# A change to a kernel

A Trainium2 kernel in raw Bass. Each change is traced through the code before it is run; then its result is given, and at the end why.

## The inputs

From the reference program:

~~~python
D_MODEL = 1024
BATCH = 1
SEQ = 256
DEPTH = 1
GRID_W = 64
CTX_LEN = 256
RMS_EPS = 1e-6
SHORT_CONV = 3
D_HYENA = 512
HYENA_ORDER = 2
HYENA_EMB_BANDS = 16
HYENA_EMB_DIM = 1 + 2 * HYENA_EMB_BANDS
HYENA_FILTER_HIDDEN = 64
HYENA_DECAY_TARGET = 1e-2
HYENA_MIN_DECAY = math.log(HYENA_DECAY_TARGET) / 1.5
HYENA_MAX_DECAY = math.log(HYENA_DECAY_TARGET) / 0.3
MLSTM_HEADS = 4
MLSTM_HEAD_DIM = 128
D_MLSTM = MLSTM_HEADS * MLSTM_HEAD_DIM
MLSTM_CHUNK = 128
N_BRANCHES = 2
HY_COLS = (HYENA_ORDER + 1) * D_HYENA
ML_COLS = 4 * D_MLSTM
GATE_COLS = 4 * MLSTM_HEADS
MERGE_COLS = N_BRANCHES * D_MODEL
ML_START = HY_COLS
GATE_START = ML_START + ML_COLS
MERGE_START = GATE_START + GATE_COLS
D_IN_PROJ = MERGE_START + MERGE_COLS
N_EXPERTS = 16
EC_CAPACITY_FACTOR = 2
D_FF_EXPERT = 2 * D_MODEL
DEPTH_2 = 2
HEAD_DIM = 64
ATTN_GROUPS = ((128, 1), (512, 4), (2048, 16))
N_GROUPS = len(ATTN_GROUPS)
HEADS_PER_GROUP = 6
N_ATTN_HEADS = N_GROUPS * HEADS_PER_GROUP
def setup_inputs(seed=0):
    out = dict(first_inputs(seed))
    for name, value in second_inputs(seed + 1).items():
        if name != "x":
            out[name + "_2"] = value
    return out
def setup_inputs(seed=0):
    import zlib
    import numpy as np
    out = dict(_drawn_inputs(seed))
    spreads = {}
    factors = {'b_ada': 3.164,
     'norm_mix_g': 8.0,
     'norm_ffn_g': 38.953,
     'hy_f_b1': 8.0,
     'hy_f_w2': 2.803,
     'hy_f_b2': 7.081,
     'hy_f_w3': 2.897,
     'ml_norm_g': 64.0,
     'rel_bias_2': 8.0,
     'b_in_2': 8.0,
     'ctx': 8.0,
     'c_ctx': 8.0,
     'b_in': 4.856,
     'ml_conv': 8.0,
     'w_branch_ml': 2.889,
     'final_norm_g': 2.704}
    for name, (base, spread) in spreads.items():
        noise = np.random.default_rng([zlib.crc32(name.encode()), seed]).standard_normal(out[name].shape)
        drawn = base * np.exp(spread * noise) if base else spread * noise
        out[name] = __import__('jax').numpy.asarray(drawn.astype(out[name].dtype))
    for name, factor in factors.items():
        out[name] = (out[name] * factor).astype(out[name].dtype)
    return out
~~~

## The kernel

This version passes the check below. Parts that the changes do not touch are left out, as marked.

~~~python
from contextlib import ExitStack
import numpy as np
import concourse.bass as bass
from concourse import mybir
F32 = mybir.dt.float32
F32R = mybir.dt.float32r
ACT = mybir.ActivationFunctionType
ALU = mybir.AluOpType
AX = mybir.AxisListType
P = 128
T = 256
D = 1024
# ... lines 13 to 22 left out
HYC = 512
# ... lines 24 to 29 left out
AH, AD, NG = 18, 64, 3
# ... lines 31 to 37 left out
LN_EPS = 1e-5
NEG = -1e30
C_ADA, C_NMIX, C_NFFN, C_BIN, C_BMERGE = 0, 48, 56, 64, 92
# ... lines 41 to 48 left out
        self.first, self.engine, self.count, self.per = {}, [], [], {"A": 0, "V": 0}
    def add(self, name, n, engines="V"):
        self.first[name] = len(self.engine)
        for i in range(n):
            e = engines[i % len(engines)]
            self.per[e] += 1
            self.engine.append(e)
            self.count.append(self.per[e])
# ... lines 57 to 65 left out
        self.count[u] = self.count[v] - 1
    def at(self, name, i=0):
        return self.first[name] + i
# ... lines 69 to 119 left out
def plan_units():
    u = Units()
    u.add("pack_b", 1)
# ... lines 123 to 143 stand in the diff
    u.add("mgT", 1)
# ... lines 145 to 202 left out
def kernel_program(nc, a, k, out):
    U = plan_units()
    with ExitStack() as ctx:
        def sb(name, cols, rows=P):
            return ctx.enter_context(nc.sbuf_tensor(name + "_sb", [rows, cols], F32))
        def sem(name):
            return ctx.enter_context(nc.semaphore(name))
        bank = [ctx.enter_context(nc.psum_tensor(f"bank{i}", [P, 512], F32)) for i in range(8)]
        arena_r = {}
        with ExitStack() as places:
            def part_tensor(name, cols):
                return places.enter_context(nc.sbuf_tensor(name + "_parts", [P, cols], F32R))
# ... lines 215 to 232 left out
        def region(off, *dims):
            n = int(np.prod(dims))
            v = arena[:, off:off + n]
            if len(dims) == 2:
                return v.rearrange("p (a b) -> p a b", a=dims[0])
            if len(dims) == 3:
                return v.rearrange("p (a b c) -> p a b c", a=dims[0], b=dims[1])
            if len(dims) == 4:
                return v.rearrange("p (a b c d) -> p a b c d", a=dims[0], b=dims[1], c=dims[2])
            return v
# ... lines 243 to 247 left out
        ones = sb("ones", P)
        filtK = region(0, 2, 2, 2, 512)
        filt = region(4096, 2, 2, 2, 512)
        gates = region(4096, 16, T)
# ... lines 252 to 258 stand in the diff
        ctxn = region(13312, 2, D)
        xn = region(15376, 2, D)
# ... lines 261 to 271 left out
        tri = region(23592, 2, 2, T)
# ... lines 273 to 282 stand in the diff
        Utmp = region(25640, 4, 512)
# ... lines 284 to 351 left out
        skipb = arena[0:1, 22336:23360]
# ... lines 353 to 357 left out
        cst = sb("cst", 8)
        mcols = sb("mcols", 48 + 16)
        w_gate = sb("w_gate", KD * 16)
        b_rows = sb("b_rows", 512 + 16)
# ... lines 362 to 364 left out
        soft = (sm[:, 56:64], sm[:, 112:120])
# ... lines 366 to 372 stand in the diff
        G4 = gl[:, 0:64].rearrange("p (s k h) -> p s k h", s=4, k=4)
# ... lines 374 to 377 left out
        pack_ac_loads = [
# ... lines 379 to 389 stand in the diff
            (tri.rearrange("p a b c -> p (a b c)"), k["tri"]), (sel4[:], k["sel4"]),
            (w_gate[:].rearrange("p (k c) -> p k c", k=KD),
             a["w_in"][0].rearrange("(k p) c -> p k c", p=P)[:, :, GATE0:MERGE0]),
# ... lines 393 to 400 stand in the diff
            freed_dve rel_saved rel_ready moe_landed xn2_ready x1_ready aff_ready rank_ready sel_ready
# ... lines 402 to 431 left out
        def in_slots(c0, *last):
            first = len(slots)
# ... lines 434 to 442 left out
        S_V = len(slots)
# ... lines 444 to 482 left out
        def add_half(key, src, unit, part=False):
# ... lines 484 to 496 left out
        for l in range(DEPTH_2):
            w2 = a["w_in_2"][l]
# ... lines 499 to 550 left out
        def wait_emptied(eng, name, n=None):
            last = {}
            i0 = U.first[name]
            total = n
            if total is None:
                later = [f for f in U.first.values() if f > i0]
                total = (min(later) if later else len(U.engine)) - i0
            for u in range(i0, i0 + total):
                last[U.engine[u]] = max(U.count[u], last.get(U.engine[u], 0))
            for e, v in last.items():
                eng.wait_ge(freed[e], v)
        block = ctx.enter_context(nc.Block())
        @block.sync
        def _(sp):
# ... lines 565 to 581 left out
            sp.dma_start(ident[:], k["ident"]).then_inc(s["pack_b_landed"], 16)
            sp.dma_start(colB[0:80], a["pack_b"]).then_inc(s["pack_b_landed"], 16)
            for n, (parts, last) in enumerate(slots):
                if n >= RING:
                    if n == S_OUT:
                        sp.wait_ge(s["unit_done"], U.at("bc5", 1) + 1)
                        for h in range(2):
                            sp.dma_start(part(N_PRE + h, 0, arena),
                                         by_k(a["w_out"][0])[:, 4 * h:4 * h + 4, 512:D]).then_inc(s["out_landed"], 16)
                    if n in (RING, RING + 2):
                        sp.wait_ge(s["slab_used"], (n - RING) // 2 + 1)
                    else:
                        sp.wait_ge(s["unit_done"], slots[n - RING][1] + 1)
                if n == S_KC:
                    (off, size), src = parts[0]
                    dst = ring[:, (n % RING) * SLOT + off:(n % RING) * SLOT + off + size]
                    sp.dma_start(dst.rearrange("p (k c) -> p k c", k=src.shape[1]), src).then_inc(s["key_landed"], 16)
# ... lines 599 to 607 stand in the diff
            sp.wait_ge(s["unit_done"], U.at("uf1", 3) + 1)
# ... lines 609 to 612 left out
            sp.wait_ge(s["unit_done"], U.at("brh1") + 1)
            expert_load(0, 0, place_of(0))
            sp.wait_ge(s["unit_done"], U.at("brh3") + 1)
# ... lines 616 to 619 left out
            sp.wait_ge(s["unit_done"], U.at("out1", 1) + 1)
            for j in (5, 6):
                expert_load(0, j, place_of(j))
            sp.wait_ge(s["unit_done"], U.at("out1.last") + 1)
            for j in (7, 8, 9):
                expert_load(0, j, place_of(j))
            sp.wait_ge(s["unit_done"], U.at("route") + 1)
# ... lines 627 to 637 left out
            for n, (src, _, _, _) in enumerate(halves):
# ... lines 639 to 642 left out
                else:
                    sp.wait_ge(s["unit_done"], halves[n - RING][2] + 1)
# ... lines 645 to 677 left out
        def _(pool):
            g = nc.gpsimd
            g.memset(sTad, 0.0)
            g.memset(ones[:], 1.0)
            g.memset(cst[:, 0:1], EPS)
            g.memset(cst[:, 1:2], 1.0).then_inc(s["cst_set"], 1)
            g.memset(cst[:, 2:3], LN_EPS).then_inc(s["cst_set"], 1)
            for dst, src in pack_ac_loads:
# ... lines 686 to 692 stand in the diff
            g.memset(vc[:, :, :, 128:129], 1.0).then_inc(s["vaug_ones"], 1)
            def low_parts(m0, m1):
                for m in range(m0, m1):
                    n = split_slots[m]
                    pool.wait_ge(s["pre_hi"], m + 1)
# ... lines 698 to 701 left out
                    ins.then_inc(s["pre_lo"], 1)
            in_mixer = split_slots.index(S_BR)
            low_parts(0, in_mixer)
            pool.wait_ge(s["unit_done"], U.at("num3.1") + 1)
# ... lines 706 to 710 left out
            for n in range(len(halves)):
                pool.wait_ge(s["hi_ready"], n + 1)
                low, high = half(n, ring_r)
                if n == 1:
                    for q in range(4):
                        g.tensor_tensor(low[:, q], half(n)[0][:, q], high[:, q].bitcast(F32), ALU.subtract).then_inc(s["first_lo"], 1)
# ... lines 717 to 719 left out
                g.tensor_tensor(low, half(n)[0], high.bitcast(F32), ALU.subtract).then_inc(s["lo_ready"], 1)
        @block.scalar
        def _(act):
            A = nc.scalar
            chain = [0]
            def link(ins):
                chain[0] += 1
                ins.then_inc(s["act_step"], 1)
                act.wait_ge(s["act_step"], chain[0])
            def take(name, i=0):
                u = U.at(name, i)
                assert U.engine[u] == "A", name
                act.wait_ge(s["unit_done"], u + 1)
                return bank[u % 8]
            def give(ins):
                ins.then_inc(s["freed_act"], 1)
# ... lines 736 to 755 stand in the diff
                    act.wait_ge(s["unit_done"], U.at(f"adacol{batch - 1}", 3 if batch > 1 else 0) + 1)
                give(A.copy(adarows[batch][:, i], b[:]))
            root(1, sm[:, 8:10], sm[:, 4:6])
# ... lines 759 to 766 stand in the diff
                assert split_slots[m] == n
                cast[0] += 1
                if n < N_PRE:
                    arrived(act, n)
                else:
                    act.wait_ge(s["out_landed"], 32)
                A.copy(part(n, 1), part(n, 0, ring if n < N_PRE else arena)).then_inc(s["pre_hi"], 1)
            def modulate(name, dst3, g0, src, sh0=0):
                act.wait_ge(s["m_ready"], 2)
                for i in range(4):
                    if U.engine[U.at(name, i)] == "A":
                        b = take(name, i)
                        for j in range(2):
                            d = 2 * i + j
                            ins = A.activation(dst3[:, d], b[:, j * T:(j + 1) * T], ACT.Identity,
                                               scale=gcol[:, g0 + d:g0 + d + 1], bias=adaT[:, sh0 + d, src:src + 1])
                        give(ins)
            wait_emptied(act, "hx")
            act.wait_ge(s["m_ready"], 1)
# ... lines 786 to 791 stand in the diff
            act.wait_ge(s["ctx_var"], 1)
            A.activation(sm[:, 10:12], sm[:, 6:8], ACT.Sqrt).then_inc(s["ctx_sqrt"], 1)
            def raw(name, n, tile0, k, second=None):
                for i in range(n):
# ... lines 796 to 800 left out
                    for j in range(2):
                        c = C_BIN + tile0 + 2 * i + j
                        ins = A.activation(praw[:, (k + i) % 4, j], b[:, j * T:(j + 1) * T], ACT.Identity,
                                           bias=colA[:, c:c + 1])
# ... lines 805 to 809 left out
            act.wait_ge(s["x_split"], 1)
# ... lines 811 to 828 stand in the diff
            silu_conv(2, kcT[:, 0:2])
            silu_conv(3, kcT[:, 2:4])
            high_part(S_Q)
            high_part(S_Q + 1)
# ... lines 833 to 835 left out
            A.activation(gl[:, 96:128], gl[:, 96:128], ACT.Ln, bias=cst[:, 1:2]).then_inc(s["softplus_l"], 1)
# ... lines 837 to 843 left out
            for d in range(2):
                ins = A.activation(rw(5)[:, d * T:(d + 1) * T], rw(1)[:, d * T:(d + 1) * T], ACT.Exp,
                                   bias=rsm[:, 2 + d:3 + d])
# ... lines 847 to 852 left out
            for d in range(2):
                A.activation(rw(0)[:, d * T:(d + 1) * T], rw(4)[:, d * T:(d + 1) * T], ACT.Exp, scale=-1.0,
                             bias=rsm[:, 4 + d:5 + d])
# ... lines 856 to 873 left out
            def merge_gates(name, n, g0):
                for i in range(n):
                    b = take(name, i)
                    for j in range(2):
                        m = g0 + 2 * i + j
                        ins = A.activation(gates[:, m], b[:, j * T:(j + 1) * T], ACT.Sigmoid,
                                           bias=colA[:, C_BMERGE + m:C_BMERGE + m + 1])
# ... lines 881 to 884 left out
            for h in range(HEADS):
# ... lines 886 to 889 left out
                for t in range(2):
# ... lines 891 to 893 left out
                    for d in range(2):
                        c = 16 + (d * 2 + t) * 4 + h
                        ins = A.activation(tmpB[:, t, d], b[:, d * 129:(d + 1) * 129], ACT.Identity,
                                           scale=mcols[:, c:c + 1])
# ... lines 898 to 949 left out
            def result_root(t):
                act.wait_ge(s["var_ready"], 4 + t)
                A.activation(sm[:, 8 + t:9 + t], sm[:, 4 + t:5 + t], ACT.Sqrt,
                             bias=cst[:, 0:1]).then_inc(s["sqrt_ready"], 1)
# ... lines 954 to 961 left out
            def set_aside(name, i, c=None):
                high_parts(halves_by(name, 2 * i + 1) + AHEAD)
                for j in range(2):
# ... lines 965 to 969 left out
                    A.activation(spare[:, n % 3], bank[u % 8][:, T:2 * T], ACT.Identity,
                                 bias=0.0 if c is None else colC[:, c + j:c + j + 1]).then_inc(s["spared"], 1)
# ... lines 972 to 986 left out
            def norm_root(t):
                nroot[0] += 1
                act.wait_ge(s["var_ready"], nroot[0])
                A.activation(sm[:, 8 + t:9 + t], sm[:, 25 + 2 * t:26 + 2 * t], ACT.Sqrt,
                             bias=cst[:, 2:3]).then_inc(s["sqrt_ready"], 1)
# ... lines 992 to 1000 left out
            for l in range(DEPTH_2):
# ... lines 1002 to 1044 left out
                for i in range(8):
                    b = take_folded(f"gr{l}.{i}", 0, l * P + E_GG + 2 * i)
                    if i >= 2:
                        act.wait_ge(s["freed_dve"], U.count[U.at(f"yrT{l}.{i - 2}")])
# ... lines 1049 to 1058 left out
                for i in range(2, NF // 2):
                    b = take_folded(f"ffg{l}.{i}")
                    if i < 4:
                        act.wait_ge(s["freed_dve"], U.count[U.at(f"ffun{l}", i - 2)])
                    else:
                        act.wait_ge(s["freed_dve"], U.count[U.at(f"ffu{l}.{i - 2}")])
# ... lines 1065 to 1070 left out
        def _(dve):
            V = nc.vector
            chain = [0]
            def link(ins):
                chain[0] += 1
                ins.then_inc(s["dve_step"], 1)
                dve.wait_ge(s["dve_step"], chain[0])
            def take(name, i=0):
                u = U.at(name, i)
                assert U.engine[u] == "V", name
                dve.wait_ge(s["unit_done"], u + 1)
                return bank[u % 8]
            def give(ins):
                ins.then_inc(s["freed_dve"], 1)
            def tt(o, i0, i1, op=ALU.mult):
                return V.tensor_tensor(o, i0, i1, op)
            def stt(o, i0, sc, i1, op0, op1):
                return V.scalar_tensor_tensor(o, i0, sc, i1, op0, op1)
# ... lines 1089 to 1109 stand in the diff
            V.tensor_copy(colA[:, 0:108], b[:, 0:108])
# ... lines 1111 to 1118 stand in the diff
            def mean_square(src3, t0, n):
                for t in range(n):
                    for h in range(2):
# ... lines 1122 to 1133 stand in the diff
                    dve.wait_ge(s["unit_done"], U.at(f"adacol{batch - 1}", 3 if batch > 1 else 0) + 1)
# ... lines 1135 to 1141 left out
            dve.wait_ge(s["x_landed"], 16)
            mean_square(x3, 0, 2)
# ... lines 1144 to 1164 stand in the diff
                    b = take(f"adacol{batch}", i)[:].rearrange("p (c g s) -> p c s g", c=4, g=4)[:, :, 0:2]
                    give(V.tensor_reduce(adaT[:, c0 + 4 * i:c0 + 4 * i + 4], b, AX.X, ALU.add))
                dve.wait_ge(s["freed_dve"], U.count[U.at(f"adacol{batch}", 3)])
                link(tt(adaT[:, c0:c0 + 16], adaT[:, c0:c0 + 16], colA[:, c0:c0 + 16].unsqueeze(2).broadcast_to([P, 16, 2]), ALU.add))
            def make_diag(chunk, dst, signal):
                for d in range(8):
                    ins = V.tensor_scalar(dst[:, d], ident[:], adaT[:, 8 * chunk + d, 0:1], None, ALU.mult)
                ins.then_inc(signal, 1)
            def gains(g0, j, r0, gc):
                link(stt(gcol[:, g0:g0 + 8], adaT[:, r0:r0 + 8, j], 1.0, colA[:, gc:gc + 8], ALU.add, ALU.mult))
            b = take("adacol0")[:].rearrange("p (c n r) -> p n c r", c=4, n=4)[:, :, :, 0:2]
# ... lines 1176 to 1182 stand in the diff
            for d in range(BY_DVE):
                V.tensor_scalar(modulated[:, d], modulated[:, d], gcol[:, d:d + 1], adaT[:, d, 0:1],
# ... lines 1185 to 1191 stand in the diff
                        b = take(name, i)
                        for j in range(2):
                            d = 2 * i + j
                            ins = V.tensor_scalar(dst3[:, d], b[:, j * T:(j + 1) * T], gcol[:, g0 + d:g0 + d + 1],
                                                  adaT[:, sh0 + d, src:src + 1], ALU.mult, ALU.add)
                        give(ins)
            dve.wait_ge(s["ctx_landed"], 16)
            mean_square(ctxn, 2, 2)
            variance(2)
            dve.sem_inc(s["ctx_var"], 1)
            dve.wait_ge(s["ctx_sqrt"], 1)
            link(V.reciprocal(sm[:, 14:16], sm[:, 10:12]))
            for t in range(2):
                ins = V.tensor_scalar(ctxn[:, t], ctxn[:, t], sm[:, 14 + t:15 + t], None, ALU.mult)
            ins.then_inc(s["ctx_norm"], 1)
            dve.wait_ge(s["x_high"], 1)
# ... lines 1208 to 1224 stand in the diff
                L = T // rows
                for j in range(2):
                    link(V.tensor_scalar(dst[:, j], src[:, j], colB[:, wc + stride + j:wc + stride + j + 1], None, ALU.mult))
# ... lines 1228 to 1231 left out
                for j in range(2):
# ... lines 1233 to 1235 left out
                    ins = stt(y[:, :, 0:L - 1], v[:, :, 1:L], colB[:, c:c + 1], y[:, :, 0:L - 1], ALU.mult, ALU.add)
# ... lines 1237 to 1239 left out
            conv(0, kT[:, 0:2], D_MLC + 4, 8, 4, U.at("kx", 0))
# ... lines 1241 to 1250 stand in the diff
            dve.wait_ge(s["unit_done"], U.at("kc", 1) + 1)
            tt(hc_pair[1], modulated, hc_pair[0].bitcast(F32), ALU.subtract).then_inc(s["c_split"], 1)
            gate_weights = w_gate[:].rearrange("p (k c) -> p k c", k=KD)
            link(V.tensor_copy(wg_pair[0], gate_weights))
            tt(wg_pair[1], gate_weights, wg_pair[0].bitcast(F32), ALU.subtract).then_inc(s["wg_split"], 1)
# ... lines 1256 to 1268 left out
            dve.sem_inc(s["freed_dve"], 1)
# ... lines 1270 to 1278 left out
            dve.wait_ge(s["freed_dve"], U.count[U.at("crow", 1)])
# ... lines 1280 to 1287 left out
            dve.wait_ge(s["freed_dve"], U.count[U.at("xrow", 1)])
# ... lines 1289 to 1298 left out
            dve.sem_inc(s["freed_dve"], 1)
# ... lines 1300 to 1325 left out
            dve.sem_inc(s["freed_dve"], 1)
# ... lines 1327 to 1341 left out
                dve.sem_inc(s["freed_dve"], 1)
# ... lines 1343 to 1354 left out
            def spectrum(o):
                b = take(f"uT{o}", 1)
                if o:
                    dve.wait_ge(s["unit_done"], U.at("uf0", 3) + 1)
                give(V.tensor_copy(unat[:, 1], b[:]))
                if o:
                    wait_emptied(dve, "hT")
                    link(V.tensor_copy(yb_pair[0], YB))
                    tt(yb_pair[1], YB, yb_pair[0].bitcast(F32), ALU.subtract).then_inc(s["yb_split"], 1)
                    dve.wait_ge(s["unit_done"], U.at("yo0", 1) + 1)
                for f in range(2):
                    bc_, bs = take(f"uf{o}", 2 * f)[:], take(f"uf{o}", 2 * f + 1)[:]
                    Kr, Ks = filtK[:, o, 0, f], filtK[:, o, 1, f]
                    tt(Utmp[:, 0], bc_, Ks)
                    link(tt(Utmp[:, 1], bs, Ks))
                    tt(bc_, bc_, Kr)
                    link(tt(bs, bs, Kr))
                    give(tt(Y[:, 0, f], bc_, Utmp[:, 1], ALU.subtract))
                    give(tt(Y[:, 1, f], bs, Utmp[:, 0], ALU.add))
                    dve.wait_ge(s["freed_dve"], U.count[U.at(f"uf{o}", 2 * f + 1)])
                dve.sem_inc(s["y_spec"], 1)
# ... lines 1376 to 1438 left out
                dve.sem_inc(s["freed_dve"], 1)
# ... lines 1440 to 1449 left out
                dve.sem_inc(s["freed_dve"], 1)
# ... lines 1451 to 1480 left out
            dve.sem_inc(s["freed_dve"], 1)
# ... lines 1482 to 1591 left out
            dve.sem_inc(s["freed_dve"], 2)
# ... lines 1593 to 1621 left out
                        dve.sem_inc(s["freed_dve"], 1)
# ... lines 1623 to 1657 left out
                dve.sem_inc(s["freed_dve"], 1)
                return b
            for l in range(DEPTH_2):
# ... lines 1661 to 1674 left out
                    dve.sem_inc(s["freed_dve"], 2)
# ... lines 1676 to 1685 left out
                def rotated(j, i):
                    hh = sum(QKR_AT[:j]) + i
                    b2 = fold_first(f"qkr{l}.{j}.{i}", 0)[:].rearrange("p (q t) -> p q t", q=2)
                    cos2 = rope[:, 0].unsqueeze(1).broadcast_to([P, 2, T])
                    sin2 = rope[:, 1].unsqueeze(1).broadcast_to([P, 2, T])
# ... lines 1691 to 1695 left out
                def masked_scores(j):
# ... lines 1697 to 1701 left out
                    scale = -AD ** -0.5
# ... lines 1703 to 1758 left out
                    dve.sem_inc(s["freed_dve"], 1)
# ... lines 1760 to 1768 left out
                    dve.sem_inc(s["freed_dve"], 1)
# ... lines 1770 to 1798 left out
                    dve.sem_inc(s["freed_dve"], 1)
# ... lines 1800 to 1811 left out
        def _(pe):
            M = nc.tensor
            def open_unit(name, i=0):
                u = U.at(name, i)
                if u >= 8:
                    v = u - 8
                    pe.wait_ge(freed[U.engine[v]], U.count[v])
                return bank[u % 8]
            def close(ins):
                ins.then_inc(s["unit_done"], 1)
            def mm(o, l, r, first=True, last=True):
                return M.matmul(o, l, r, start=first, stop=last)
# ... lines 1824 to 1833 left out
            def split_T(name, i, n, pair, nk=KD, c0=0):
# ... lines 1835 to 1837 left out
                for j in range(2):
# ... lines 1839 to 1843 left out
                    if j == 0:
                        pe.wait_ge(s["pre_lo"], split_slots.index(n) + 1)
# ... lines 1846 to 1848 left out
            def split_N(name, i, n0, pair, t, made=None, between=None):
                b = open_unit(name, i)
                c = slice(t * P, (t + 1) * P)
                for q in range(KD):
                    if q == 4 and between is not None:
                        between()
                    if q % 4 == 0:
                        pe.wait_ge(s["pre_hi"], split_slots.index(n0 + q // 4) + 1)
# ... lines 1857 to 1861 left out
                for q in range(KD):
                    if q % 4 == 0:
                        pe.wait_ge(s["pre_lo"], split_slots.index(n0 + q // 4) + 1)
                    ins = mm(b[:], pair[0][:, q, c], part(n0 + q // 4, 0)[:, q % 4], False, q == KD - 1)
                close(ins)
            def turn(name, src3, n=4, ready=None, count=0):
                for i in range(n):
                    if ready and i % 2 == 0:
                        pe.wait_ge(ready, count + i // 2 + 1)
                    b = open_unit(name, i)
                    for j in range(2):
                        for t in range(2):
                            ins = tr(b[:, j * T + t * P:j * T + t * P + P], src3[:, t, (2 * i + j) * P:(2 * i + j + 1) * P])
                    close(ins)
# ... lines 1876 to 1883 left out
            def ada_turn(batch):
                for i in range(4):
                    wait_emptied(pe, f"ada{batch}.{i}")
                for i in range(4):
# ... lines 1888 to 1890 left out
                    for c in range(4):
# ... lines 1892 to 1912 stand in the diff
            b = open_unit("pack_ac")
            M.transpose(b[:, 0:108], colA[0:108, :], ident[0:108, 0:108])
# ... lines 1915 to 1924 stand in the diff
                arrived(pe, i)
# ... lines 1926 to 1933 left out
            b = open_unit("ada0.0")
# ... lines 1935 to 1962 stand in the diff
# ... lines 1963 to 1965 left out
            def gemm_slot_T(n, name, i0, xT, turned, nk=KD, width=512):
# ... lines 1967 to 1991 left out
# ... lines 1992 to 2005 stand in the diff
                for t in range(2):
                    split_N(name, t, S_V, pair, t)
            pe.wait_ge(s["wg_split"], 1)
# ... lines 2009 to 2018 left out
            pe.wait_ge(s["late_landed"], 16 * len(late_loads))
# ... lines 2020 to 2547 left out
def constants():
# ... lines 2549 to 2562 left out
    tt = np.linspace(0.0, 1.0, T, dtype=f)[:, None]
# ... lines 2564 to 2568 left out
    win = np.exp(-tt * deltas).astype(f)
# ... lines 2570 to 2608 left out
def kernel(**inputs):
# ... lines 2610 to 2612 left out
    arrays, a, k = {}, {}, {}
    for name in _INS:
        v = np.ascontiguousarray(inputs[name])
        arrays[name] = v
# ... lines 2617 to 2623 left out
    packs = {
        "pack_a": np.concatenate([rows["b_ada"], rows["norm_mix_g"], rows["norm_ffn_g"], b_in[0:GATE0].reshape(-1, P),
                                  b_in[MERGE0:].reshape(-1, P)]),
        "pack_b": np.concatenate([rows[n] for n in ("hy_conv", "ml_conv", "ml_norm_g", "c", "c_ctx")]),
# ... lines 2628 to 2633 stand in the diff
    for name, v in constants().items():
        arrays["const_" + name] = np.ascontiguousarray(v)
# ... lines 2636 to 2640 left out
~~~

## The check

Each version is built for the chip and then run in the instruction-level simulator with its race detector on. The run must end, and the outputs must be finite and agree with the reference within bounds. A version can fail by a data race, a semaphore race, a deadlock, NaN or inf, wrong values, a read of memory that it has not written, or a refusal by the build. The simulator fills memory that was never written with NaN and refuses most reads of bytes that still belong to an earlier tile. The race detector takes semaphore waits and drains, with what follows from them, as order. Queue order serves between TensorE's matmuls and transposes, except in the row-tile case below; on another engine it does not order a compute instruction's write after an earlier compute instruction's read, whatever the distance. It also counts as data races, when nothing orders them, two engines on one PSUM bank and 32-partition quadrant, reads included; two matmuls from different row tiles of one tiling mode into one bank and quadrant; and two Pool instructions in which different Q7 cores both read or both write the same 16 partitions, the cores being counted from each operand's start partition. A wait on an engine's compute instruction covers its earlier compute instructions. Most reads of SBUF or PSUM bytes last written under another tensor's name are refused, padding included.

## Change 1, to the kernel above

~~~diff
--- before.py
+++ after.py
@@ -123,21 +123,20 @@
     u.add("sin1", 1)
     u.add("pack_ac", 1)
     u.add("sin2", 1)
-    u.add("filt0", 3)
+    u.add("filt0", 4)
     u.add("ada0.0", 1, "A")
-    u.add("filt3", 1)
+    u.add("filt1", 4)
+    u.add("hx", 4, "A")
     u.add("reltab", 1)
-    u.add("hx", 4, "A")
-    u.add("filt4", 1)
+    u.add("spec0", 5, "AV")
     u.add("ada0.1", 1)
-    u.add("filt5", 1)
+    u.add("spec5", 1)
     u.add("adacol0", 1)
-    u.add("filt6", 2)
     u.add("unused", 5)
+    u.add("spec6", 2, "AV")
     u.add("kx", 2, "A")
     u.add("hc", 4, "AV")
     u.add("kc", 2, "A")
-    u.add("filtK", 8, "AV")
     u.add("ada1.0", 1, "A")
     u.add("vx", 2)
     u.add("vc", 2)
@@ -252,7 +251,7 @@
         adarows = [region(at, 4, 512) for at in (8192, 13312, 13312)]
         zhy = region(8192, 12, T)
         win = region(10240, 2, 512)
-        w3 = region(11264, 2048)
+        w3 = region(11264, 2, 512)
         qT = region(11264, 4, T)
         kT = region(12288, 4, T)
         NUM = region(13312, 2, 4, 2, 129)
@@ -273,10 +272,9 @@
         dft = region(24616, 2, 2, T)
         dft_in, dft_out = region(24616, 2, T), region(25128, 2, 2, P)
         praw = region(25640, 4, 2, T)
-        emb = region(25640, T)
-        w1s = region(25896, 64)
-        w2s = region(25960, 64)
-        sv = region(26024, 4, T)
+        pack_f = region(25640, 450)
+        emb, w1s, w2s, fb = pack_f[:, 0:T], pack_f[:, T:T + 64], pack_f[:, T + 64:T + 192], pack_f[:, T + 192:T + 194]
+        sv = region(26104, 4, T)
         sTad = region(27688, 8, 32)
         YB = region(27688, 4, T)
         kcT = region(28712, 4, T)
@@ -366,7 +364,6 @@
         dftw = sb("dftw", 2)
         selsum = sb("selsum", 2)
         sel4 = sb("sel4", 512, 4)
-        fb = sb("fb", 2, 64)
         def rw(i):
             return rows[0:4, i * 512:(i + 1) * 512]
         rsm = rows[0:4, 3072:3136]
@@ -379,11 +376,6 @@
             (colA[0:108], a["pack_a"]),
             (colC[0:66].rearrange("p (l c) -> p l c", l=2), a["pack_c"].rearrange("l p c -> p l c")),
         ]
-        sin1_loads = [(emb[0:33], k["emb"]), (w1s[0:33], a["hy_f_w1"][0]), (fb[:, 0:1], a["hy_f_b1"].rearrange("a b -> b a"))]
-        sin2_loads = [(w2s[0:64], a["hy_f_w2"][0]), (fb[:, 1:2], a["hy_f_b2"].rearrange("a b -> b a"))]
-        table_loads = [
-            (dft.rearrange("p a b c -> p (a b c)"), k["dft"]), (dftw[:], k["dftw"]),
-        ]
         small_loads = [(distmask, k["distmask"]), (onehot, k["onehot"]), (rel_bias, a["rel_bias_2"])]
         late_loads = [
             (selsum[:], k["selsum"]),
@@ -393,8 +385,8 @@
             (b_rows[:, 0:512], spread_row(a["b_in"], ML0 + 1024, 512)),
             (b_rows[:, 512:528], spread_row(a["b_in"], GATE0, 16)),
         ]
-        names = """x_landed ctx_landed pack_b_landed pack_ac_landed tables_landed sin1_landed sin2_landed w3_landed
-            win_landed skip_landed small_landed late_landed x_high x_split c_high c_split out_landed pre_hi pre_lo wg_split yb_split z_split ctx_var ctx_sqrt cst_set x_norm ctx_norm filt_sum sin_arg1
+        names = """x_landed ctx_landed pack_b_landed pack_ac_landed tables_landed filter_landed w3_landed
+            win_landed skip_landed small_landed late_landed x_high x_split c_high c_split out_landed pre_hi pre_lo wg_split yb_split z_split ctx_var ctx_sqrt cst_set x_norm ctx_norm skip_added sin_arg1
             sin_arg2 sin1_ready sin2_ready silu_c cols_ready conv_done qk_ready vaug_ones lf_ready
             m_ready softplus_arg softplus_l w_row_arg w_row inter_arg inter_rows w_arg w_exp hm_ready
             y_spec z_folded half_dft_landed merged_ready bc_diag dve_step act_step var_ready sqrt_ready unit_done freed_act
@@ -599,9 +591,11 @@
                     sp.sem_inc(landed[n % RING], 16)
                 load(n, parts[1:] if n == S_KC else parts)
                 if n == 0:
+                    sp.dma_start(w3.rearrange("p o c -> p (o c)"), a["pack_w3"]).then_inc(s["w3_landed"], 16)
                     sp.dma_start(x3, a["x"][0].rearrange("(t p) d -> p t d", p=P)).then_inc(s["x_landed"], 16)
-                    sp.dma_start(w3[0:64], a["hy_f_w3"][0]).then_inc(s["w3_landed"], 16)
                     sp.dma_start(win.rearrange("p t c -> p (t c)"), k["win"]).then_inc(s["win_landed"], 16)
+                if n == 1:
+                    sp.dma_start(dft.rearrange("p a b c -> p (a b c)"), k["dft"]).then_inc(s["tables_landed"], 16)
                 if n == S_KC:
                     sp.dma_start(ctxn, a["ctx"][0].rearrange("(t p) d -> p t d", p=P)).then_inc(s["ctx_landed"], 16)
             wait_emptied(sp, "hT")
@@ -686,7 +680,12 @@
                 g.dma_start(dst, src).then_inc(s["pack_ac_landed"], 16)
             for dst, src in small_loads:
                 g.dma_start(dst, src).then_inc(s["small_landed"], 16)
-            pool.wait_ge(s["unit_done"], U.at("filt6", 1) + 1)
+            pool.wait_ge(s["skip_landed"], 16)
+            for o in range(2):
+                pool.wait_ge(s["freed_dve"], U.count[U.at("filt0", 2 * o + 1)])
+                g.tensor_tensor(filt[0:1, 0, o], filt[0:1, 0, o], skipb[:, o * 512:(o + 1) * 512].unsqueeze(1).broadcast_to([1, 2, 512]),
+                                ALU.add).then_inc(s["skip_added"], 1)
+            pool.wait_ge(s["unit_done"], U.at("spec5") + 1)
             for dst, src in late_loads:
                 g.dma_start(dst, src).then_inc(s["late_landed"], 16)
             g.memset(vx[:, :, :, 128:129], 1.0)
@@ -736,20 +735,19 @@
             def root(k, dst, src):
                 act.wait_ge(s["var_ready"], k)
                 A.activation(dst, src, ACT.Sqrt).then_inc(s["sqrt_ready"], 1)
-            for dst, src in sin1_loads:
-                act.dma_start(dst, src).then_inc(s["sin1_landed"], 16)
-            for dst, src in sin2_loads:
-                act.dma_start(dst, src).then_inc(s["sin2_landed"], 16)
+            act.dma_start(pack_f, a["pack_f"]).then_inc(s["filter_landed"], 16)
+            act.dma_start(skipb, a["hy_skip"].rearrange("a o c -> a (o c)")).then_inc(s["skip_landed"], 16)
+            act.dma_start(dftw[:], k["dftw"]).then_inc(s["tables_landed"], 16)
             act.wait_ge(s["cst_set"], 2)
             A.activation(cst[:, 7:8], cst[:, 1:2], ACT.Silu)
             act.wait_ge(s["cols_ready"], 1)
             A.activation(sTad[:, :, 0], colB[:, D_C:D_C + 8], ACT.Silu)
             A.activation(sTad[:, :, 1], colB[:, D_CC:D_CC + 8], ACT.Silu).then_inc(s["silu_c"], 1)
-            act.dma_start(skipb, a["hy_skip"].rearrange("a o c -> a (o c)")).then_inc(s["skip_landed"], 16)
             act.wait_ge(s["sin_arg1"], 1)
             A.activation(sv[0:64, 1], sv[0:64, 0], ACT.Sin).then_inc(s["sin1_ready"], 1)
             act.wait_ge(s["sin_arg2"], 1)
-            A.activation(sv[0:64, 3], sv[0:64, 2], ACT.Sin).then_inc(s["sin2_ready"], 1)
+            A.activation(sv[:, 3], sv[:, 2], ACT.Sin).then_inc(s["sin2_ready"], 1)
+            A.activation(sv[:, 1], sv[:, 2], ACT.Sin, scale=cst[:, 3:4]).then_inc(s["sin2_ready"], 1)
             def ada_row(batch, i):
                 b = take(f"ada{batch}.{i}")
                 if batch:
@@ -759,8 +757,12 @@
             give(A.copy(adarows[0][:, 1], take("ada0.0")[:]))
             for i in range(4):
                 give(A.copy(modulated[:, 2 * i:2 * i + 2].rearrange("p k t -> p (k t)"), take("hx", i)[:]))
-            for dst, src in table_loads:
-                act.dma_start(dst, src).then_inc(s["tables_landed"], 16)
+            act.wait_ge(s["tables_landed"], 32)
+            def spectrum(name, j, i):
+                o, f, q = i // 4, (i // 2) % 2, i % 2
+                give(A.activation(filtK[:, o, q, f], take(name, j)[:], ACT.Identity, scale=dftw[:, f:f + 1]))
+            for i in (0, 2, 4):
+                spectrum("spec0", i, i)
             cast = [0]
             def high_part(n):
                 m = cast[0]
@@ -786,6 +788,7 @@
             for d in range(BY_DVE, KD):
                 A.activation(modulated[:, d], modulated[:, d], ACT.Identity, scale=gcol[:, d:d + 1],
                              bias=adaT[:, d, 0:1]).then_inc(s["x_mod_act"], 1)
+            spectrum("spec6", 0, 6)
             act.wait_ge(s["x_mod_act"], KD - BY_DVE)
             act.wait_ge(s["x_mod_dve"], BY_DVE)
             A.copy(hx_pair[0], modulated).then_inc(s["x_high"], 1)
@@ -811,18 +814,13 @@
             modulate("hc", modulated, 8, 1)
             wait_emptied(act, "hc")
             A.copy(hc_pair[0], modulated).then_inc(s["c_high"], 1)
+            high_part(S_V)
+            high_part(S_V + 1)
             raw("kc", 2, 16, 2)
             act.wait_ge(s["rel_ready"], 1)
             act.dma_start(rel_table, relbuf.unsqueeze(1).broadcast_to([AH, P, 384])).then_inc(s["rel_saved"], 16)
-            high_part(S_V)
-            high_part(S_V + 1)
-            act.wait_ge(s["tables_landed"], 16 * len(table_loads))
-            for i in range(0, 8, 2):
-                b = take("filtK", i)
-                o, f, q = i // 4, (i // 2) % 2, i % 2
-                give(A.activation(filtK[:, o, q, f], b[:], ACT.Identity, scale=dftw[:, f:f + 1]))
             ada_row(1, 0)
-            act.wait_ge(s["unit_done"], U.at("filtK", 7) + 1)
+            act.wait_ge(s["unit_done"], U.at("spec6", 1) + 1)
             act.dma_start(arena[:, 24616:25640], k["half_dft"]).then_inc(s["half_dft_landed"], 16)
             silu_conv(0, kT[:, 0:2])
             silu_conv(1, kT[:, 2:4])
@@ -1089,21 +1087,23 @@
             def inv_root(k, var, rt, inv):
                 dve.wait_ge(s["sqrt_ready"], k)
                 link(V.reciprocal(inv, rt))
+            V.memset(cst[0:64, 3:4], 1.0)
+            V.memset(cst[64:P, 3:4], -1.0)
             give(V.tensor_copy(colB[:, 0:80], take("pack_b")[:, 0:80]))
             dve.wait_ge(s["freed_dve"], U.count[U.at("pack_b")])
             dve.sem_inc(s["cols_ready"], 1)
-            def sine_arg(b, col, dst, tmp):
+            def sine_arg(b, bias, dst, tmp):
                 magic, c1 = 12582912.0, 6.28125
                 c2 = 2 * np.pi - c1
-                link(V.tensor_scalar(dst, b, fb[:, col:col + 1], None, ALU.add))
+                link(V.tensor_scalar(dst, b, bias, None, ALU.add))
                 link(V.tensor_scalar(tmp, dst, 1 / (2 * np.pi), magic, ALU.mult, ALU.add))
                 link(V.tensor_scalar(tmp, tmp, -magic, None, ALU.add))
                 link(stt(dst, tmp, -c1, dst, ALU.mult, ALU.add))
                 link(stt(dst, tmp, -c2, dst, ALU.mult, ALU.add))
                 return V.tensor_scalar(dst, dst, 3.1415925, -3.1415925, ALU.min, ALU.max)
             b = take("sin1")
-            dve.wait_ge(s["sin1_landed"], 16 * len(sin1_loads))
-            link(sine_arg(b[0:64, 0:T], 0, sv[0:64, 0], sv[0:64, 3]))
+            dve.wait_ge(s["filter_landed"], 16)
+            link(sine_arg(b[0:64, 0:T], fb[0:64, 0:1], sv[0:64, 0], sv[0:64, 3]))
             dve.sem_inc(s["sin_arg1"], 1)
             dve.sem_inc(s["freed_dve"], 1)
             b = take("pack_ac")
@@ -1111,8 +1111,8 @@
             give(V.tensor_copy(colC[:].rearrange("p (l c) -> p l c", l=2)[:, :, 0:66],
                                b[:, P:3 * P].rearrange("p (l c) -> p l c", l=2)[:, :, 0:66]))
             b = take("sin2")
-            dve.wait_ge(s["sin2_landed"], 16 * len(sin2_loads))
-            link(sine_arg(b[0:64, 0:T], 1, sv[0:64, 2], sv[0:64, 0]))
+            link(sine_arg(b[:, 0:T], fb[:, 1:2], sv[:, 2], sv[:, 0]))
+            link(V.memset(sv[64:P, 2, 0:1], 0.0))
             dve.sem_inc(s["sin_arg2"], 1)
             dve.sem_inc(s["freed_dve"], 1)
             bn = sm[:, 64:64 + 48].rearrange("p (t h c) -> p t h c", t=4, h=2)
@@ -1122,12 +1122,12 @@
                         ins = V.bn_stats(bn[:, t0 + t, h], src3[:, t, h * 512:(h + 1) * 512])
                     link(ins)
                     link(V.bn_aggr(sm[:, 16 + 2 * (t0 + t):18 + 2 * (t0 + t)], bn[:, t0 + t].rearrange("p h c -> p (h c)")))
-            def filter_products(name, i0, n, first=0, unused=0):
-                for j in range(n):
-                    t, o, side = (i0 + j) // 4, ((i0 + j) // 2) % 2, (i0 + j) % 2
-                    b = take(name, first + j)
-                    ins = tt(filt[:, t, o, side], b[:], win[:, t])
-                    ins.then_inc(s["freed_dve"], 1 if j < n - 1 else 1 + unused)
+            def filter_products(t):
+                for j in range(4):
+                    give(tt(filt[:, t, j // 2, j % 2], take(f"filt{t}", j)[:], win[:, t]))
+            def spectrum(name, j, i):
+                o, f, q = i // 4, (i // 2) % 2, i % 2
+                give(V.tensor_scalar(filtK[:, o, q, f], take(name, j)[:], dftw[:, f:f + 1], None, ALU.mult))
             def ada_row(batch, i):
                 b = take(f"ada{batch}.{i}")
                 if batch:
@@ -1144,21 +1144,21 @@
             variance(0)
             dve.sem_inc(s["var_ready"], 1)
             dve.wait_ge(s["win_landed"], 16)
-            filter_products("filt0", 0, 1)
+            filter_products(0)
             inv_root(1, sm[:, 4:6], sm[:, 8:10], sm[:, 12:14])
             for t in range(2):
                 ins = V.tensor_scalar(xn[:, t], x3[:, t], sm[:, 12 + t:13 + t], None, ALU.mult)
             ins.then_inc(s["x_norm"], 1)
-            filter_products("filt0", 1, 2, 1)
-            filter_products("filt3", 3, 1)
+            filter_products(1)
             b = take("reltab")
             dve.wait_ge(s["small_landed"], 16 * len(small_loads))
             give(tt(relbuf, distmask, b[0:AH, 0:384], ALU.subtract))
             dve.wait_ge(s["freed_dve"], U.count[U.at("reltab")])
             dve.sem_inc(s["rel_ready"], 1)
-            filter_products("filt4", 4, 1)
+            for i in (1, 3):
+                spectrum("spec0", i, i)
             give(tt(adarows[0][:, 0], take("ada0.1")[:], adarows[0][:, 1], ALU.add))
-            filter_products("filt5", 5, 1)
+            spectrum("spec5", 0, 5)
             def ada_columns(batch):
                 c0 = 16 * batch
                 for i in range(4):
@@ -1176,7 +1176,7 @@
             columns0, bias0 = (v.rearrange("p (n c) s -> p n c s", n=4) for v in
                                (adaT[:, 0:16], colA[:, 0:16].unsqueeze(2).broadcast_to([P, 16, 2])))
             link(tt(columns0, b, bias0, ALU.add))
-            dve.sem_inc(s["freed_dve"], 1)
+            dve.sem_inc(s["freed_dve"], 6)
             gains(0, 0, 8, C_NMIX)
             dve.sem_inc(s["m_ready"], 1)
             wait_emptied(dve, "hx")
@@ -1185,7 +1185,7 @@
                                 ALU.mult, ALU.add).then_inc(s["x_mod_dve"], 1)
             gains(8, 1, 8, C_NMIX)
             dve.sem_inc(s["m_ready"], 1)
-            filter_products("filt6", 6, 2, unused=5)
+            spectrum("spec6", 1, 7)
             def modulate(name, dst3, g0, src, sh0=0):
                 for i in range(4):
                     if U.engine[U.at(name, i)] == "V":
@@ -1208,17 +1208,6 @@
             tt(hx_pair[1], modulated, hx_pair[0].bitcast(F32), ALU.subtract).then_inc(s["x_split"], 1)
             dve.wait_ge(s["x_split"], 1)
             modulate("hc", modulated, 8, 1)
-            dve.wait_ge(s["skip_landed"], 16)
-            for o in range(2):
-                link(V.memset(filt[0:1, 0, o, 1], 0.0))
-                link(tt(filt[0:1, 0, o, 0], filt[0:1, 0, o, 0], skipb[:, o * 512:(o + 1) * 512], ALU.add))
-            difference = region(29096, 512)
-            for t in range(2):
-                for o in range(2):
-                    link(tt(difference, filt[:, t, o, 0], filt[:, t, o, 1], ALU.subtract))
-                    link(tt(filt[:, t, o, 0], filt[:, t, o, 0], filt[:, t, o, 1], ALU.add))
-                    link(V.tensor_copy(filt[:, t, o, 1], difference))
-            dve.sem_inc(s["filt_sum"], 1)
             def conv(k, dst, wc, stride, rows, last_unit):
                 dve.wait_ge(s["freed_act"], U.count[last_unit])
                 src = praw[:, k % 4]
@@ -1241,10 +1230,6 @@
             conv(1, kT[:, 2:4], D_MLC + 6, 8, 4, U.at("kx", 1))
             conv(2, kcT[:, 0:2], D_MLC + 4, 8, 1, U.at("kc", 0))
             conv(3, kcT[:, 2:4], D_MLC + 6, 8, 1, U.at("kc", 1))
-            for i in range(1, 8, 2):
-                b = take("filtK", i)
-                o, f, q = i // 4, (i // 2) % 2, i % 2
-                give(V.tensor_scalar(filtK[:, o, q, f], b[:], dftw[:, f:f + 1], None, ALU.mult))
             dve.wait_ge(s["vaug_ones"], 1)
             dve.wait_ge(s["late_landed"], 16 * len(late_loads))
             dve.wait_ge(s["c_high"], 1)
@@ -1892,21 +1877,26 @@
                         d = 4 * (i % 2) + c
                         ins = tr(b[:, c * P:(c + 1) * P], row[:, d:D:8] if by_rows else row[:, d * P:(d + 1) * P])
                     close(ins)
-            def filter_rows(name, i0, n, unused=0):
-                for j in range(n):
-                    t, c = divmod(i0 + j, 4)
-                    b = open_unit(name, j)
-                    ins = mm(b[:], sv[0:64, 3, t * P:(t + 1) * P], w3[0:64, 512 * c:512 * c + 512])
-                    ins.then_inc(s["unit_done"], 1 if j < n - 1 else 1 + unused)
-                for i in range(unused):
-                    open_unit("unused", i)
+            def filter_rows(t):
+                for j in range(4):
+                    o, side = divmod(j, 2)
+                    b = open_unit(f"filt{t}", j)
+                    if t == 0:
+                        pe.wait_ge(s["sin2_ready"], side + 1)
+                    close(mm(b[:], sv[:, 3 - 2 * side, t * P:(t + 1) * P], w3[:, o]))
+            def spectrum(name, j, i):
+                o, f, q = i // 4, (i // 2) % 2, i % 2
+                b = open_unit(name, j)
+                for t in range(2):
+                    ins = mm(b[:], dft[:, q, t, f * P:(f + 1) * P], filt[:, t, o, q], t == 0, t == 1)
+                close(ins)
             def keep_clock(b, n):
                 for i in range(n):
                     mm(b[:, 0:P], ident[:], ident[:])
             pe.wait_ge(s["pack_b_landed"], 32)
             b = open_unit("pack_b")
             close(M.transpose(b[:, 0:80], colB[0:80, :], ident[0:80, 0:80]))
-            pe.wait_ge(s["sin1_landed"], 16 * len(sin1_loads))
+            pe.wait_ge(s["filter_landed"], 16)
             b = open_unit("sin1")
             close(mm(b[0:64, 0:T], w1s[0:33], emb[0:33]))
             pe.wait_ge(s["pack_ac_landed"], 16 * len(pack_ac_loads))
@@ -1915,10 +1905,9 @@
             M.transpose(b[:, P:P + 66], colC[0:66, 0:P], ident[0:66, 0:66])
             close(M.transpose(b[:, 2 * P:2 * P + 66], colC[0:66, P:2 * P], ident[0:66, 0:66]))
             b = open_unit("sin2")
-            keep_clock(b, 3)
-            pe.wait_ge(s["sin2_landed"], 16 * len(sin2_loads))
+            keep_clock(b, 5)
             pe.wait_ge(s["sin1_ready"], 1)
-            close(mm(b[0:64, 0:T], w2s[0:64], sv[0:64, 1]))
+            close(mm(b[:, 0:T], w2s[0:64], sv[0:64, 1]))
             pe.wait_ge(s["cst_set"], 2)
             pe.wait_ge(s["silu_c"], 1)
             def ada_slab(b, i):
@@ -1935,28 +1924,33 @@
             ada_slab(b, 0)
             keep_clock(bank[U.at("sin1") % 8], 4)
             pe.wait_ge(s["w3_landed"], 16)
-            pe.wait_ge(s["sin2_ready"], 1)
-            filter_rows("filt0", 0, 3)
-            keep_clock(bank[U.at("sin2") % 8], 12)
+            filter_rows(0)
             close(ada_slab(b, 1))
-            filter_rows("filt3", 3, 1)
+            filter_rows(1)
+            pe.wait_ge(s["x_norm"], 1)
+            turn("hx", xn)
             pe.wait_ge(s["small_landed"], 16 * len(small_loads))
             b = open_unit("reltab")
             close(mm(b[0:AH, 0:384], rel_bias, onehot))
-            pe.wait_ge(s["x_norm"], 1)
-            turn("hx", xn)
+            pe.wait_ge(s["tables_landed"], 32)
+            pe.wait_ge(s["skip_added"], 2)
+            wait_emptied(pe, "filt1")
+            spectrum("spec0", 0, 0)
             b = open_unit("ada0.1")
             ada_slab(b, 2)
-            filter_rows("filt4", 4, 1)
-            keep_clock(open_unit("filt5"), 12)
+            for i in range(1, 5):
+                spectrum("spec0", i, i)
             close(ada_slab(b, 3))
-            filter_rows("filt5", 5, 1)
+            spectrum("spec5", 0, 5)
             wait_emptied(pe, "ada0.1")
             b = open_unit("adacol0")
             for c in range(4):
                 ins = tr(b[:, c * P:(c + 1) * P], adarows[0][:, 0, c * P:(c + 1) * P])
-            close(ins)
-            filter_rows("filt6", 6, 2, unused=5)
+            ins.then_inc(s["unit_done"], 6)
+            for i in range(5):
+                open_unit("unused", i)
+            for i in range(2):
+                spectrum("spec6", i, 6 + i)
             def spread(name, dg):
                 for n in range(2):
                     b = open_unit(name, n)
@@ -1992,14 +1986,6 @@
             pe.wait_ge(s["ctx_norm"], 1)
             turn("hc", ctxn)
             gemm_slot_T(S_KC, "kc", 0, modulated, "hc")
-            pe.wait_ge(s["filt_sum"], 1)
-            pe.wait_ge(s["tables_landed"], 16 * len(table_loads))
-            for i in range(8):
-                o, f, q = i // 4, (i // 2) % 2, i % 2
-                b = open_unit("filtK", i)
-                for t in range(2):
-                    ins = mm(b[:], dft[:, q, t, f * P:(f + 1) * P], filt[:, t, o, q], t == 0, t == 1)
-                close(ins)
             ada_product(1, 0)
             for name, pair, made in (("vx", hx_pair, "x_split"), ("vc", hc_pair, "c_split")):
                 pe.wait_ge(s[made], 1)
@@ -2628,6 +2614,15 @@
         "pack_c": np.stack([np.concatenate([b_in_2[l, c0:c0 + n].reshape(-1, P)
                                             for c0, n in ((QK_A, 2304), (QK_R, 2048), (G_R, 4096))]) for l in range(DEPTH_2)]),
     }
+    w2, b2 = arrays["hy_f_w2"][0], arrays["hy_f_b2"][0]
+    pack_f = np.zeros((P, T + 194), np.float32)
+    pack_f[0:33, 0:T] = constants()["emb"]
+    pack_f[0:33, T:T + 64] = arrays["hy_f_w1"][0]
+    pack_f[0:64, T + 64:T + 192] = np.concatenate([w2, w2], axis=1)
+    pack_f[0:64, T + 192] = arrays["hy_f_b1"][0]
+    pack_f[:, T + 193] = np.concatenate([b2, b2])
+    packs["pack_f"] = pack_f
+    packs["pack_w3"] = arrays["hy_f_w3"][0].reshape(64, 2, 2, HYC).transpose(2, 0, 1, 3).reshape(P, 2 * HYC).copy()
     for name, v in packs.items():
         arrays[name] = v
         a[name] = nc.dram_tensor(name, v.shape, F32, kind="ExternalInput").ap()
~~~

### Trace

1. Hunks, in order.
   - Units are re-planned: filt0 4, filt1 4, spec0 5, spec5, spec6 2. This changes some of the early PSUM banks.
   - `w3` becomes [128, 2, 512].
   - `emb/w1s/w2s/fb` become slices of `pack_f`, and `sv` moves to 26104.
   - `fb` and the load lists go. The semaphores become `filter_landed` and `skip_added`.
   - SP loads the new w3, and dft at n==1. Pool adds skip.
   - ACT takes early DMAs, a second Sin and early spectrum units. `high_part(S_V)` moves before raw kc.
   - DVE gets `cst[:,3]`, a 128-row sine argument, new filter products and spectrum. Its sum/difference block goes.
   - PE gets the new order. The host builds `pack_f` and `pack_w3`.

2. Unit numbers: pack_b 0, sin1 1, pack_ac 2, sin2 3, filt0 4-7, ada0.0 8, filt1 9-12, hx 13-16, reltab 17, spec0 18-22, ada0.1 23, spec5 24, adacol0 25, unused 26-30, spec6 31-32, kx 33-34, hc 35-38, kc 39-40. From filt0 through kc there are 37 units. The old plan has 3+1+1+1+4+1+1+1+1+2+5+2+4+2+8 = 37. The A total is 1+4+3+1+2+2+2 = 15, against the old 1+4+2+2+2+4 = 15. Later banks and counts do not move.

3. `unit_done` order on PE. ada0.0 opens early but closes after `filter_rows(0)`, at value 9. filt1 gives 13, hx 17, reltab 18, spec0 0 gives 19, spec0 1-4 give 23, ada0.1 gives 24, spec5 gives 25. adacol0 adds 6, giving 31, and spec6 ends at 33. Every value equals index + 1.

4. `freed_dve`: pack_b 1, sin1 2, pack_ac 3, sin2 4, filt0 5-8, filt1 9-12, reltab 13, spec0.1/.3 14-15, ada0.1 16, spec5 17, adacol0 plus unused 18-23 (`sem_inc(..., 6)`), spec6.1 24. The DVE code runs in that order. `freed_act`: ada0.0 1, hx 2-5, spec0.0/.2/.4 6-8, spec6.0 9, then kx. The ACT code matches.

5. Do two engines meet in a bank? ada0.1 holds bank 7 while spec0 1-4 use banks 3-6; u23 waits for u15. ada0.0 holds bank 0 while filt0 uses banks 4-7. kx1 (bank 2) waits only for an unused V count, yet spec0.0 is read there by ACT. `open_unit("unused", 0)` has already made PE wait on u18's A count, and the other four opens cover u19-u22. `keep_clock` into bank 1 follows `sin1_ready`, which follows DVE's linked read of that bank.

6. Deadlock? x_norm needs var_ready and ACT's root, which follows the Sins; DVE does only filt0 before it. PE reaches the x_norm wait after filt1, whose u12 needs filt0.0 freed. `skip_added` needs freed_dve 6 and 8 and the skip DMA; Pool waits for nothing else before it in the printed lines. spec0 1-4 need filt1 and hx freed, both earlier on their readers. The cycle does not exist.

7. Filter arithmetic. `pack_w3` transposes (k, o, side, c) to (side, k, o, c), so row = 64·side + k and `w3[:, o]` stacks both sides. sv[:,3] = [sin; sin] gives the sum. sv[:,1] = [sin; -sin], by `scale=cst[:, 3:4]`, gives the difference. `3 - 2 * side` selects 3, then 1. The old code zeroed side 1 at time 0; the new memset of `sv[64:P, 2, 0:1]` gives sin 0 = 0 there. Skip must then enter both sum and difference, and Pool adds it to both halves of `filt[0:1, 0, o]`. The window is multiplied in before skip, as before.

8. Is sv ordered? PE reads sv[0:64,1] for sin2. ACT rewrites sv[:,1] after `sin_arg2`, which DVE raises after taking sin2. sv[:,0] as scratch follows ACT's read through `sin1_ready`, then PE, then sin2. The zero memset comes after a linked clamp and is itself linked. PE waits sin2_ready 1, then 2. All 128 rows of sv[:,1] and sv[:,3] are written. The `cst[:,3:4]` memsets precede `sin_arg2` on DVE. Both sine arguments stay within ±3.1415925.

9. Packed inputs. Width is 256+64+128+2 = 450; the region ends at 26090, below 26104, and sv ends at 27128, below sTad at 27688. `w2s[0:64]` has 128 columns, so sin2 fills 128 partitions. fb column 1 holds b2 twice. PE and DVE wait `filter_landed` 16. praw later overwrites these bytes, including sv[:,2], which ACT itself read. Queue order does not serve, but sin2_ready 2, PE, then the kx take orders it.

10. `tables_landed` is incremented by one ACT and one SP DMA. The Trainium skill (DMA: Bandwidth & Descriptors) warns that an intermediate value tells nothing about which transfer landed. Both printed waits are for the full 32. DVE has no own wait for dftw, but its take follows PE's wait.

11. filt reads: PE waits `skip_added` 2 and filt1 emptied (12), which covers filt0. Pool waits counts 6 and 8, the second side of each o. Both its operands start at partition 0 and lie in SBUF, so the engine may access them, and the two adds touch different columns.

12. filtK is now written early, into 0-4096. The old writes came while the rings, modulated, hx_pair, hc_pair and relbuf lived, so those lie elsewhere. x3's place is not printed; its printed readers end before x_norm, which PE awaits before hx and spec0. Places of distmask and onehot are left out. half_dft overwrites dft only after spec6.1, the last reader.

13. adarows: DVE reads `adarows[0][:, 1]`, written by ACT. hx3 (u16, bank 0) opens only after ada0.0 is freed, and ada0.1 closes later, so the read is ordered.

14. Moved `high_part(S_V)`: ACT waits for slots that SP loads. Should those loads await kc, PE closes kc without ACT's raw kc: it needs hc emptied, done before. RING is not printed. Their relative order in split_slots does not change.

15. Removed waits: `filt_sum` is replaced by filt1 emptied plus skip_added. The filtK.7 wait becomes spec6.1. Pool's late loads wait for spec5, after hx and reltab. The dft and late destinations against unseen regions stay an open risk.

16. No fault is found. The riskiest access is the earlier load of dft and write of filtK; PE's wait for 32, the x_norm wait and spec6.1 before half_dft close what is printed. The forecast is that it passes.

Verdict before the run: it passes the check (chance of passing: 84 in 100).

### Result

The version passed the check.

## Why change 1 passed

A near version failed with a data race:

~~~text
RaceCondition: Serialization hazard (Pool instruction with Q7 core 4 writing SBUF partitions 64-79 then Pool instruction with Q7 core 0 writing SBUF partitions 64-79): the earlier instruction is Pool instruction #9 and engine Pool is only synchronized with Pool instructions through #4 when the current instruction issues; two Q7 cores both reading, or both writing, the same 16 SBUF partitions at the same time can corrupt data and hang the Pool engine (seen on trn2 hardware). Make the Pool engine wait for the earlier instruction's completion before it issues the current one.
Earlier instruction:
I-800 :  PL Memset out=[dt.float32@cst_sb_set+2:[[8, 128], [1, 1]]] mode=Const constant=925353388 
[cut]
~~~

From that version to this one:

~~~diff
--- before.py
+++ after.py
@@ -676,7 +676,5 @@
             g.memset(cst[:, 0:1], EPS)
             g.memset(cst[:, 1:2], 1.0).then_inc(s["cst_set"], 1)
-            g.memset(cst[:, 2:3], LN_EPS)
-            g.memset(cst[0:64, 3:4], 1.0)
-            g.memset(cst[64:P, 3:4], -1.0).then_inc(s["cst_set"], 1)
+            g.memset(cst[:, 2:3], LN_EPS).then_inc(s["cst_set"], 1)
             for dst, src in pack_ac_loads:
                 g.dma_start(dst, src).then_inc(s["pack_ac_landed"], 16)
@@ -1090,4 +1088,6 @@
                 dve.wait_ge(s["sqrt_ready"], k)
                 link(V.reciprocal(inv, rt))
+            V.memset(cst[0:64, 3:4], 1.0)
+            V.memset(cst[64:P, 3:4], -1.0)
             give(V.tensor_copy(colB[:, 0:80], take("pack_b")[:, 0:80]))
             dve.wait_ge(s["freed_dve"], U.count[U.at("pack_b")])
~~~

The easiest place to break was the new sign column, `cst[:, 3:4]`, which needs one constant on partitions 0-63 and another on 64-127. The near version wrote it on Pool. There `g.memset(cst[64:P, 3:4], -1.0)` starts at partition 64, so Q7 core 0 serves 64-79. The preceding `g.memset(cst[:, 2:3], LN_EPS)` starts at 0, so core 4 writes the same partitions, with no wait between. The columns differ, but the hazard goes by partitions. The message names the earlier memset by `cst_sb_set+2` and its constant, the bits of 1e-5. The later one is cut from the print, but core 0 writing partitions 64-79 means an operand that starts at 64, and the only Pool instruction with such a start that the repair takes away is the memset at 64.

The rule comes from the message and the check's text; the Trainium skill adds that consecutive Pool instructions are no barrier between Q7 cores. The passing version writes column 3 with `V.memset`. Both memsets precede linked DVE instructions and `dve.sem_inc(s["sin_arg2"], 1)`, for which ACT waits before it reads `scale=cst[:, 3:4]`. The Pool compute operands printed in this change start at partition 0, `filt[0:1, 0, o]` included, so no two cores meet there.

The algebra holds too: stacked `w3` with `sv[:, 3]` and `sv[:, 1]` gives sum and difference, and `sv[64:P, 2, 0:1]` set to 0 keeps the old zero at time 0.

The trace in hindsight. The forecast was right. Steps 7 and 8 decided it: they derive the sum and difference, and place the column-3 memsets before `sin_arg2`. Step 11 notes that the Pool adds start at partition 0, but no step says why the partition-64 memset belongs on DVE, the point on which the near version failed.

Recounted: 37 units, 15 of them A, `freed_dve` 24 after spec6.1, `unit_done` 33 after spec6, `pack_f` ending at 26090. Steps 12, 14 and 15 rested in part on left-out lines: x3's place, the places of distmask and onehot, RING, and the unseen regions that the early dft and late destinations might meet. The pass settles those doubts for the simulator's check; the chip was not run.

To carry over. When a constant that differs by partition half is added, check on which engine it is written: a Pool instruction that starts at partition 64 counts its Q7 cores from there, and needs a wait after a Pool instruction starting at 0 that writes the same partitions, even in other columns.
